# A change to a kernel

A Trainium2 kernel in raw Bass. Each change is traced through the code before it is run; then its result is given, and at the end why.

## The inputs

From the reference program:

~~~python
D_MODEL = 1024
BATCH = 1
SEQ = 512
DEPTH = 1
D_MIX = D_MODEL
HEAD_DIM = 64
GDN_HEADS = (D_MIX // 2) // HEAD_DIM
GDN_WIDTH = GDN_HEADS * HEAD_DIM
CONV_K = 4
CHUNK = 64
SWA_Q_HEADS = (D_MIX // 2) // HEAD_DIM
SWA_KV_HEADS = 2
SWA_GROUP = SWA_Q_HEADS // SWA_KV_HEADS
SWA_Q_WIDTH = SWA_Q_HEADS * HEAD_DIM
SWA_KV_WIDTH = SWA_KV_HEADS * HEAD_DIM
WINDOW = 128
BLOCK = 128
ROPE_THETA = 10000.0
N_GROUPS = 4
EXPERTS_PER_GROUP = 8
N_EXPERTS = N_GROUPS * EXPERTS_PER_GROUP
TOP_K = 2
D_EXPERT = D_MODEL // 4
EPS = 1e-6
IN_WIDTHS = (GDN_WIDTH, GDN_WIDTH, GDN_WIDTH, GDN_WIDTH, GDN_HEADS, GDN_HEADS,
             SWA_Q_WIDTH, SWA_KV_WIDTH, SWA_KV_WIDTH)
IN_WIDTH = sum(IN_WIDTHS)
MIX_OUT_WIDTH = GDN_WIDTH + SWA_Q_WIDTH
HEAD_DIM_2 = 128
HEADS_PER_GROUP = 4
DILATED_GROUPS = ((128, 1), (512, 4), (2048, 16))
N_GROUPS_2 = 3
N_ATTN_HEADS = N_GROUPS_2 * HEADS_PER_GROUP
ATTN_QKV_WIDTH = N_ATTN_HEADS * HEAD_DIM_2
BAND_BLOCK = 128
LRU_WIDTH = D_MODEL
def setup_inputs(seed=0):
    out = dict(first_inputs(seed))
    for name, value in second_inputs(seed + 1).items():
        if name != "x":
            out[name + "_2"] = value
    return out
def setup_inputs(seed=0):
    import zlib
    import numpy as np
    out = dict(_drawn_inputs(seed))
    spreads = {}
    factors = {'q_norm': 5.17,
     'k_norm': 5.405,
     'sinks': 63.76,
     'b_group': 22.529,
     'b_router': 7.832,
     'lru_b_x_2': 8.0,
     'lru_b_a_2': 8.0,
     'ffn2_norm_post_2': 3.785}
    for name, (base, spread) in spreads.items():
        noise = np.random.default_rng([zlib.crc32(name.encode()), seed]).standard_normal(out[name].shape)
        drawn = base * np.exp(spread * noise) if base else spread * noise
        out[name] = __import__('jax').numpy.asarray(drawn.astype(out[name].dtype))
    for name, factor in factors.items():
        out[name] = (out[name] * factor).astype(out[name].dtype)
    return out
~~~

## The kernel

This version passes the check below. Parts that the changes do not touch are left out, as marked.

~~~python
from contextlib import ExitStack
import numpy as np
import concourse.bass as bass
from concourse import mybir
F32 = mybir.dt.float32
F32R = mybir.dt.float32r
I32 = mybir.dt.int32
U32 = mybir.dt.uint32
BF16 = mybir.dt.bfloat16
ALU = mybir.AluOpType
ACT = mybir.ActivationFunctionType
AX_X = mybir.AxisListType.X
P = 128
T = 512
D = 1024
NT = T // P
KD = D // P
HD = 64
H = 8
NPAIR = H // 2
# ... lines 21 to 24 left out
CAP = P
# ... lines 26 to 39 left out
def constants():
# ... lines 41 to 43 left out
    parts = {
# ... lines 45 to 54 left out
    for b in (1, 2, 4, 8, 16, 32):
        parts[f"level{b}"] = ((c // b) % 2 == 1) & ((p // b) == (c // b) - 1)
    k = np.arange(2 * P)[None, :]
    rel = p + P - k
    parts["window"] = np.where((rel >= 0) & (rel < P), 0.0, -BIG)
    parts["iota"] = np.broadcast_to(c, (P, P))
    parts["before"] = (p < c)
    half = HD // 2
    parts["inv_freq"] = np.broadcast_to(
        np.power(np.float32(10000.0), -np.arange(half, dtype=np.float32) / np.float32(half)), (P, half))
    parts["tie4"] = np.broadcast_to(N_GRP - np.arange(N_GRP), (P, N_GRP))
    parts["tie8"] = np.broadcast_to(EPG - np.arange(EPG), (P, EPG))
    parts["partition"] = p
    for g, dil in enumerate(DILATIONS):
# ... lines 69 to 74 left out
        parts[f"bucket{g}"] = onehot
    q = T // DILATIONS[2]
    parts["phase16"] = np.where((p // q) == (c // q), 0.0, -BIG)
    at, where = 0, {}
    for name, a in parts.items():
# ... lines 80 to 82 left out
    return np.ascontiguousarray(np.concatenate([np.asarray(a, np.float32) for a in parts.values()], 1)), where
NAMES = [
    "x", "c", "positions", "w_ada", "b_ada", "norm_mix", "w_in", "conv_w", "a_log", "dt_bias", "gdn_out_norm",
# ... lines 86 to 92 left out
def build(nc, a, const_dram, out):
    ctx = ExitStack()
    with ctx:
        memory = ctx.enter_context(ExitStack())
        def sb(name, shape, dt=F32):
            tensors.append((name, shape))
# ... lines 99 to 102 left out
        SUCCESSOR = {
# ... lines 104 to 116 left out
            "c_diff": ("g_U", v), "c_exp": ("g_Grow", v), "attn_ready": ("g_oroot", 2), "attn_turned": ("w_turned", 1 + NPAIR),
            "attnT_ready": ("w_kT", 1), "rec_ready": ("w_qk", 1),
            "m_sigmoids": ("g_roots", 1), "l_mixed": ("g_diff", v), "l_rec": ("g_decay", v),
# ... lines 120 to 126 stand in the diff
            "wo_high": ("h_high", 80 + KD), "wo_low": ("h_low", 16 + KD), "o_turned": ("wab_loaded", 16),
            "o_high": ("qkv_taken", 12), "o_low": ("g_scaled", 1), "p1_low_dve": ("brow_stored", 48), "out1_half": ("p1_low_dve", 52),
            "x1_new": ("rows_loaded", 128),
            "g_parts": ("brow_ps", 1), "g_normed": ("brow_ready", 1), "skv_taken": ("const_loaded", 16),
# ... lines 131 to 137 stand in the diff
        def S(name):
            if name in SUCCESSOR:
                return S(SUCCESSOR[name][0])
            if name not in sems:
                sems[name] = ctx.enter_context(nc.semaphore(name))
            return sems[name]
        tally = {}
        def nxt(e, name, by=1):
            key = (str(e.engine), name)
            tally[key] = tally.get(key, before(name)) + by
            e.wait_ge(S(name), tally[key])
# ... lines 149 to 154 left out
        ident, ones, eps = con("ident"), con("ones"), con("eps")
        one = con("one")
# ... lines 157 to 162 left out
        cact = sb("cact", [P, KD])
        rows = sb("rows", [P, 256])
# ... lines 165 to 174 left out
        for name, shape in tensors[:-1] + [("hid_high", [P, HID]), ("hid_low", [P, HID]), ("between", [P, HI_AT - 2 * HID]),
                                           ("hT_high", [P, KD * T])]:
            split[name] = typed.enter_context(nc.sbuf_tensor(name + "_split", shape, F32R))
        typed.close()
        for name, shape in tensors[:-1] + [("low_end", [P, 8192]), ("expert_out", [P, 8192]), ("small_end", [P, 2616]),
                                           ("places", [P, 4096]), ("h2_low", [P, 4096])]:
            view = ctx.enter_context(nc.sbuf_tensor(name + "_moe", shape, F32R))
            split.setdefault(name, view)
        bank = [ctx.enter_context(nc.psum_tensor(f"bank{i}", [P, 512], F32)) for i in range(8)]
        def region(at, width, pattern=None, base=None, **kw):
            r = (A if base is None else base)[:, at:at + width]
            return r.rearrange(pattern, **kw) if pattern else r
        hflat = hT[:, :, :].rearrange("p k t -> p (k t)")
        ROWS = {}
        at = 0
# ... lines 190 to 193 left out
        def row(name):
            at, n = ROWS[name]
            return rows[:, at:at + n]
        SLOTS = []
        FIRST = {}
        def plan(name, sources):
            FIRST[name] = len(SLOTS)
            SLOTS.extend(sources)
        def t_slots(w, c0, c1):
            return [w[:, n:n + 256].rearrange("(k p) n -> p k n", p=P) for n in range(c0, c1, 256)]
# ... lines 204 to 208 left out
        w_ada, w_in, w_in2 = a["w_ada"][0], a["w_in"][0], a["w_in_2"][0]
# ... lines 210 to 234 left out
        P1 = list(range(FIRST["sq"], FIRST["z"] + 2))
# ... lines 236 to 238 left out
        def load(sp, first, count):
            for i in range(first, first + count):
                if i >= RING:
                    free = i - RING + 1
                    if (i - RING) in (P1[7], P1[8]):
                        free = P1[-1] + 1
                    sp.wait_ge(S("slots_used"), free)
                src = SLOTS[i]
                n = src.shape[-1]
                view = ring[:, i % RING, 0:src.shape[1] * n].rearrange("p (k n) -> p k n", n=n)
                sp.dma_start(view, src).then_inc(loaded[i % RING], 16)
# ... lines 250 to 256 left out
        wab = region(28752, KD * 16, "p (k n) -> p k n", n=16)
# ... lines 258 to 274 left out
        def sp_ada1(sp, first, count):
            for i in range(first, first + count):
                sp.dma_start(ada_w[:, i], w_ada[:, 256 * i:256 * i + 256].rearrange("(k p) n -> p k n", p=P))\
                  .then_inc(S(f"ada_loaded{i}"), 16)
        def sp_const(sp):
            sp.dma_start(K[:, n_first:n_keep], const_dram[:, n_first:n_keep]).then_inc(S("const_loaded"), 16)
# ... lines 281 to 283 left out
        def act_small(act):
            at, _ = WHERE["bucket0"]
            act.dma_start(buckets[0:33, :], const_dram[0:33, at:at + 1536]).then_inc(S("buckets_loaded"), 16)
            act.dma_start(btab[0:32, :], a["rel_bias_table_2"]).then_inc(S("buckets_loaded"), 16)
            at = 0
# ... lines 289 to 299 stand in the diff
            pe.transpose(bank[0][:, 0:120], vec1[0:120, :], ident[0:120, 0:120]).then_inc(S("vectors_turned"), 1)
            nxt(pe, "vectors2_loaded", 16 * len(VEC2))
            pe.transpose(bank[1][:, 0:88], vec2[0:88, :], ident[0:88, 0:88]).then_inc(S("vectors_turned"), 1)
# ... lines 303 to 307 left out
        def act_c(act):
            nxt(act, "columns_ready")
            at, n = col("c", VEC1)
# ... lines 311 to 345 stand in the diff
            s0, gain = (8, "norm_mix") if m0 == 0 else (32, "norm_ffn")
            at, n = col(gain, VEC1)
            dve.scalar_tensor_tensor(mod[:, s0:s0 + 8], mod[:, s0:s0 + 8], 1.0, cols1[:, at:at + n],
                                     ALU.add, ALU.mult)
            dve.drain().then_inc(S("mod_ready"), 1)
        def pe_ada2(pe, u):
            pe_ada2_turn(pe, u - 1)
            if u % 2 == 0:
                s = FIRST["ada2"] + u
                need(pe, s)
                w = slot_view(s, 256)
                for k in range(KD):
                    mm = pe.matmul(bank[7][0:1, 0:256], cact[:, k:k + 1], w[:, k, :], start=(k == 0),
                                   stop=(k == KD - 1))
                mm.then_inc(S("ada_ps"), 1)
        def act_ada2(act, u):
            if u % 2 == 0:
                nxt(act, "ada_ps")
                act.activation(ada_row[0:1, :], bank[7][0:1, 0:256], ACT.Copy).then_inc(S("ada_taken"), 1)
        def pe_ada2_turn(pe, u):
# ... lines 366 to 369 left out
            else:
                nxt(pe, "ada_acc")
            for j in range(2):
                c = slice(P * j, P * j + P)
                left, right = (ada_row[0:1, c], one[0:1, :]) if u % 2 == 0 else (ada_sum[:, u // 2 % 2, c], one)
                mm = pe.matmul(bank[7][:, 256 + 2 * u + j:257 + 2 * u + j], left, right, start=True, stop=True)
# ... lines 376 to 379 left out
        def dve_ada2_part(dve, u):
            i = u // 2
            s = FIRST["ada2"] + 2 * i + 1
            w = slot_view(s, 256)
            acc = ada_sum[:, i % 2, :]
            if u % 2 == 0:
                dve.wait_ge(loaded[s % RING], 16 * (s // RING + 1))
                if i >= 2:
                    dve.wait_ge(S("slots_used"), FIRST["ada2"] + 2 * i - 2)
                dve.tensor_scalar(acc, w[:, 0, :], cact[:, 0:1], None, ALU.mult)
            for k in range(1, 4) if u % 2 == 0 else range(4, KD):
                dve.drain()
                mm = dve.scalar_tensor_tensor(acc, w[:, k, :], cact[:, k:k + 1], acc, ALU.mult, ALU.add)
            mm.then_inc(S("ada_acc" if u % 2 else "ada_half"), 1)
        def dve_ada2(dve):
            nxt(dve, "ada_turned")
            dve_mod(dve, 16, 48, bank[7][:, 256:288])
# ... lines 397 to 402 left out
        def act_hT(act, scale, shift):
            nxt(act, "mod_ready")
            for k in range(KD):
                nxt(act, "x_turned")
                if k % 2 == 0:
                    act.activation(hT[:, k, :], bank[k][:, :], ACT.Identity, bias=shift[:, k:k + 1],
                                   scale=scale[:, k:k + 1])
                    act.drain()
                    act.activation(h_hi[:, k, :], hT[:, k, :], ACT.Copy).then_inc(S("h_high"), 1)
# ... lines 412 to 417 stand in the diff
                dve.reciprocal(ss[:, t:t + 1], rstd[:, t:t + 1])
                dve.drain()
                dve.tensor_scalar(xn[:, t, :], X[:, t, :], ss[:, t:t + 1], None, ALU.mult).then_inc(S("xn_ready"), 1)
        def dve_hT(dve, scale, shift):
            for k in range(KD):
                nxt(dve, "h_high")
                if k % 2:
                    nxt(dve, "x_turned", 2)
                    dve.tensor_scalar(hT[:, k, :], bank[k][:, :], scale[:, k:k + 1], shift[:, k:k + 1],
                                      ALU.mult, ALU.add)
# ... lines 428 to 440 stand in the diff
                mm = pe.transpose(bank[KD - 1][:, t * P:(t + 1) * P], xn1[:, t, (KD - 1) * P:KD * P], ident)
            mm.then_inc(S("x_turned"), 1)
        def pe_hT(pe):
# ... lines 444 to 453 left out
        xn1 = region(24656, 4096, "p (t n) -> p t n", n=D)
        junk1 = region(1024, D)
        convacc = region(23616, 2048, "p (b t) -> p b t", b=4)
        CONV_BANKS = (6, 7, 0, 1)
# ... lines 458 to 465 left out
        SKV, Z = FIRST["skv"], FIRST["z"]
# ... lines 467 to 476 left out
        def act_p1(act, s):
            n = SLOTS[s].shape[-1]
            act.wait_ge(loaded[s % RING], 16 * (s // RING + 1))
            if s >= Z:
                act.wait_ge(S("slots_used"), P1[7 + s - Z] + 1)
            elif s - 1 >= 4:
                old = s - 4 if s - 5 >= SKV else s - 5
                act.wait_ge(S("slots_used"), old + 1)
            if s == SKV:
                nxt(act, "wab_loaded", 16)
                act.activation(skv_hi[:, :, 256:272], wab, ACT.Copy)
            act.activation(p1_hi(s, n), slot_view(s, n), ACT.Copy).then_inc(S("p1_high"), 1)
        def p1_low(e, s, done):
            n = SLOTS[s].shape[-1]
            e.wait_ge(S("p1_high"), s + 1 + before("p1_high"))
            w = slot_view(s, n)
            parts = 1 if done == "p1_low_dve" else 4
            k = w.shape[1] // parts
            for q in range(parts):
                c = slice(q * k, q * k + k)
                i = e.tensor_tensor(p1_lo(s, n)[:, c, :], w[:, c, :], p1_hi(s, n)[:, c, :].bitcast(F32), ALU.subtract)
            if s == SKV:
                i = e.tensor_tensor(ab_lo, wab, skv_hi[:, :, 256:272].bitcast(F32), ALU.subtract)
            i.then_inc(S(done), 1)
        def need_low(pe, s):
            nxt(pe, "p1_low_dve" if s < SKV or s >= Z else "p1_low_pool")
        def pe_gemm_n(pe, s, banks, first=False):
            for half in range(2):
                need_low(pe, s + half)
# ... lines 506 to 516 stand in the diff
                mm.then_inc(S("slots_used"), 1)
        def tokens(k, t):
# ... lines 519 to 524 stand in the diff
            for t in range(NT):
                c, b = slice(t * P, (t + 1) * P), bank[2 + t]
                for k in range(KD):
# ... lines 528 to 532 left out
            for i in range(NM // 2):
                s = FIRST["qkv"] + i
# ... lines 535 to 555 left out
        def pe_z(pe):
            nxt(pe, "qkv_taken", NT)
            pe_gemm_n(pe, FIRST["z"], bank[2:6])
        def act_proj1(act):
            act.activation(g_ea, row("a_log").unsqueeze(1).broadcast_to([P, NT, H]), ACT.Exp)
            for s in range(SKV, SKV + 3):
                act_p1(act, s)
# ... lines 563 to 568 left out
            for m in range(NM):
# ... lines 570 to 572 left out
                else:
                    act.wait_ge(S("slots_used"), FIRST["qkv"] + i + 1)
# ... lines 575 to 578 left out
                if j == 0 and i < 4:
                    act_p1(act, FIRST["qkv"] + i + 2)
                if m == NM - 3:
                    act_p1(act, Z)
                if m == NM - 1:
                    act_p1(act, Z + 1)
# ... lines 585 to 605 left out
        def dve_conv1(dve, m):
            at, _ = col("conv_w", VEC1)
            acc, src = convacc[:, m % 4, :], bank[CONV_BANKS[m % 4]]
# ... lines 609 to 616 left out
        def dve_proj1(dve):
            dve.wait_ge(S("slots_used"), FIRST["sq"] + 2)
# ... lines 619 to 622 left out
            dve.wait_ge(S("slots_used"), FIRST["skv"] + 1)
# ... lines 624 to 629 left out
            for m in range(NM):
# ... lines 631 to 641 left out
                if m == 9:
                    p1_low(dve, Z, "p1_low_dve")
# ... lines 644 to 646 left out
            p1_low(dve, Z + 1, "p1_low_dve")
        def dve_z(dve):
            dve.wait_ge(S("slots_used"), FIRST["z"] + 2)
# ... lines 650 to 652 left out
        def pe_qkv(pe, g, banks):
            nxt(pe, "silu_done", 4)
            for t in range(NT):
                for m in range(4):
                    mm = pe.transpose(bank[banks[t]][:, m * P:(m + 1) * P], convT[:, 4 * g + m, t * P:(t + 1) * P],
                                      ident)
                mm.then_inc(S("qkv_turned"), 1)
        def act_qkv(act, g, banks):
            for t in range(NT):
                nxt(act, "qkv_turned")
                act.activation(qkv[:, t, 512 * g:512 * g + 512], bank[banks[t]][:, :], ACT.Copy)\
# ... lines 664 to 666 left out
        def sm(at, width, pattern=None, **kw):
# ... lines 668 to 700 left out
        def dve_swa_sums(dve):
            nxt(dve, "w_squares")
            dve.tensor_reduce(w_ss[:, :, 0:H], squares_q.rearrange("p t (h e) -> p t h e", e=HD), AX_X, ALU.add)
# ... lines 704 to 709 stand in the diff
            shape = [P, NT, HD // 2]
            dve.tensor_tensor(ang, pos_f.unsqueeze(2).broadcast_to(shape),
                              con("inv_freq").unsqueeze(1).broadcast_to(shape), ALU.mult)
# ... lines 713 to 725 left out
        def pool_p1(pool):
            for s in range(SKV, Z):
                p1_low(pool, s, "p1_low_pool")
# ... lines 729 to 744 left out
        def dve_rope(dve, t):
            half = HD // 2
            for heads, src in ((H, sq4[:, t]), (2, sk3[:, t, :].rearrange("p (h e) -> p h e", e=HD))):
# ... lines 748 to 750 left out
                x1, x2 = src[:, :, 0:half], src[:, :, half:HD]
# ... lines 752 to 783 left out
        def dve_swa_turn(dve):
            nxt(dve, "w_turned")
            for j in range(NPAIR):
                nxt(dve, "w_turned")
                dve.tensor_copy(q_T[:, j, :], bank[Q_BANKS[j]][:, :]).then_inc(S("w_qT"), 1)
# ... lines 789 to 883 left out
        def act_swa(act):
# ... lines 885 to 902 left out
            def take(n):
                act.wait_ge(S("w_values"), NPAIR * (n + 1))
                act.activation(mixed[:, n, 512:1024], bank[6][:, :], ACT.Copy).then_inc(S("w_o_taken"), 1)
# ... lines 906 to 966 left out
        def dve_gdn_gate(dve):
# ... lines 968 to 971 left out
            dve.scalar_tensor_tensor(g_g, g_s, -1.0, g_ea, ALU.mult, ALU.mult).then_inc(S("g_ready"), 1)
        def scaled(e, dst, src, by, tiles=range(NT)):
# ... lines 974 to 1011 left out
        def act_gdn_prep(act):
            act.drain()
            act.activation(squares, qkv[:, :, 0:1024], ACT.Square).then_inc(S("g_squares"), 1)
# ... lines 1015 to 1017 left out
            for c in range(2):
                for i in range(2):
                    r = slice(64 * i, 64 * i + 64)
                    src = bank[6][r, 64 + 32 * c:96 + 32 * c].rearrange("p (t j i) -> p t j i", t=NT, i=2)
                    act.activation(g_dec[r, :, c, :], src[:, :, :, i], ACT.Exp)
            act.drain().then_inc(S("g_exps"), 1)
            nxt(act, "g_ss")
            act.activation(g_r, g_ss, ACT.Sqrt, bias=eps).then_inc(S("g_roots"), 1)
        def pe_gdn_sums(pe):
# ... lines 1027 to 1030 left out
            mm.then_inc(S("g_sums"), 1)
# ... lines 1032 to 1142 left out
        def act_wo(act, i):
            act.wait_ge(loaded[wo_at(i)], 16 * ((FIRST["w_out"] + i) // RING + 1))
# ... lines 1145 to 1220 left out
        def pe_xn2(pe, t):
            for half in range(2):
# ... lines 1223 to 1226 left out
                mm.then_inc(S("x_turned"), 1)
# ... lines 1228 to 1256 left out
        def act_end_step(act, s):
# ... lines 1258 to 1263 left out
            if s == LAST + 1:
                for k in range(4):
                    nxt(act, "swa_turned")
                    act.activation(swaT_hi[:, k, :], bank[SWA_BANKS[k]][:, :], ACT.Copy).then_inc(S("swa_high"), 1)
# ... lines 1268 to 1388 left out
        def act_gdn(act, first, last):
            for s in range(first, last):
                b = b_step(s)
                if b is not None:
                    t, c = b[0], b[1] // 2
                    rc = slice(64 * c, 64 * c + 64)
                    if b[1] % 2 == 0:
                        act.wait_ge(S("g_v"), 2 * t + c + 1)
                        act.activation(vnew[rc, c, :], bank[6][rc, :], ACT.Copy).then_inc(S("g_vnew"), 1)
                    else:
                        act.wait_ge(S("g_out"), 2 * t + c + 1)
                        act.activation(mixed[rc, t, 0:512], bank[7][rc, :], ACT.Copy).then_inc(S("g_o_taken"), 1)
# ... lines 1401 to 1409 left out
                for u in units(s, L0 + 1, L0 + 4):
                    act.wait_ge(S("g_Tt"), TM_AT[u, phase(u, s) - L0] + before("g_Tt"))
                    act.activation(flat(Tm[u % 2]), bank_a(u)[:, :], ACT.Copy).then_inc(S("g_Tm"), 1)
                for u in units(s, TURN, GROW):
                    p, t = phase(u, s), u // 2
                    if p < GROW and u % 2 == 0:
# ... lines 1416 to 1418 left out
                        act.activation(flat((kT, qT)[p]), bank_a(u)[:, :], ACT.Copy).then_inc(S("g_T_even"), 1)
# ... lines 1420 to 1422 left out
                for u in units(s, L0, L0 + 4):
# ... lines 1424 to 1427 left out
                    act.activation(flat(Xs[u % 2]), bank_a(u)[:, :], ACT.Copy).then_inc(S("g_Xs"), 1)
# ... lines 1429 to 1454 left out
        def dve_gdn(dve, first, last):
            for s in range(first, last):
# ... lines 1457 to 1477 left out
                for u in units(s, TURN, X1):
# ... lines 1479 to 1491 left out
                    if p == KQ:
# ... lines 1493 to 1506 left out
                        dve.tensor_tensor(tt, four(ident), ml, ALU.subtract).then_inc(S("g_T1"), 1)
# ... lines 1508 to 1539 left out
        def dve_out1(dve, t):
            tmp = region(26728, 1024, "p (b n) -> p b n", b=2)
            for half in range(2):
# ... lines 1543 to 1545 left out
                else:
                    dve.wait_ge(S("slots_used"), FIRST["w_out"] + 4)
# ... lines 1548 to 1552 left out
        def dve_xn2(dve, t):
# ... lines 1554 to 1556 left out
            for half in range(2):
                c = slice(512 * half, 512 * half + 512)
                dve.tensor_scalar(xn2[:, t % 2, c], X[:, t, c], ss[:, t:t + 1], None, ALU.mult)\
                   .then_inc(S("xn_ready"), 1)
# ... lines 1561 to 1593 left out
        SLOTS_ = 2 * T
        xn2 = region(6144, 2048, "p (b n) -> p b n", b=2)
        h2_high = region(0, 4096, "p (t n) -> p t n", base=split["low_end"], t=NT)
        h2_low = region(0, 4096, "p (t n) -> p t n", base=split["h2_low"], t=NT)
        h2tok = region(8192, 4096, "p (t n) -> p t n", t=NT)
        iota_wide = region(12288, SLOTS_)
# ... lines 1600 to 1612 left out
        def mr(at, width, pattern=None, **kw):
# ... lines 1614 to 1641 left out
        w_row = mr(0, SLOTS_ + CAP)
# ... lines 1643 to 1652 left out
        def pe_route(pe):
# ... lines 1654 to 1687 left out
            for half in range(2):
# ... lines 1689 to 1694 left out
                mm.then_inc(S("w_row_ps"), 1)
# ... lines 1696 to 1718 left out
        def act_route(act):
# ... lines 1720 to 1728 left out
            for k in range(KD):
                nxt(act, "m_x_ps", 2 if k else 1)
                act.activation(m_xT[:, k, 0:512], bank[2 * k % 8][:, :], ACT.Copy).then_inc(S("m_x_even"), 1)
            nxt(act, "m_x_ps")
            for n in range(0, 8, 2):
                s = (2 + n) % 8
                nxt(act, "r_C_turned", 2 if n else 1)
                act.activation(m_GT[:, s, :], bank[s][:, :], ACT.Copy).then_inc(S("r_CT_even"), 1)
# ... lines 1737 to 1746 left out
        def dve_route(dve):
# ... lines 1748 to 1820 left out
            dve.tensor_tensor(r_wl, r_w, r_wh.bitcast(F32), ALU.subtract).then_inc(S("w_split"), 1)
# ... lines 1822 to 1829 left out
            i.then_inc(S("w_row"), 1)
# ... lines 1831 to 1834 left out
        def pool_route(pool):
            pool.wait_ge(S("slots_used"), FIRST["w_out"] + 4)
            for s in range(8):
                i = pool.tensor_scalar(iota_wide[:, s * P:(s + 1) * P], con("iota"), float(P * s), None, ALU.add)
            i.then_inc(S("iota_wide"), 1)
            for t in (1, 2, 3, 0):
                nxt(pool, "h2_ready")
                i = pool.tensor_tensor(h2_low[:, t, :], h2tok[:, t, :], h2_high[:, t, :].bitcast(F32), ALU.subtract)
                i.then_inc(S("h2_low"), 1)
# ... lines 1844 to 1964 left out
        ITEMS = (2 * T - 1) // CAP
# ... lines 1966 to 1997 left out
        def more(e, body):
            e.wait_ge(S("r_count"), 1)
            count = e.value_load(o_count[0:1, 0:1], min_val=0, max_val=ITEMS)
# ... lines 2001 to 2005 left out
        def sp_more(sp):
            nxt(sp, "h2_ready", NT)
            def body(n):
# ... lines 2009 to 2012 left out
                sp.wait_ge(S("w_row_ps"), 2 + before("w_row_ps"))
                sp.dma_start(o_dn, flat_rows(w_down, ex, D)).then_inc(S("o_loaded"), 16)
            more(sp, body)
        def pe_more(pe):
            def body(n):
# ... lines 2018 to 2023 left out
                pe.transpose(bank[1][:, 0:P], ident, ident).then_inc(S("o_free"), 1)
# ... lines 2025 to 2044 left out
        def pe_moe_end(pe):
# ... lines 2046 to 2053 left out
            def add(dst, half, s, t):
                left = m_GT[:, s, t * P:(t + 1) * P]
# ... lines 2056 to 2130 left out
        def sp_ffn(sp, tag):
            f = FIRST[tag]
            wg, wu = a[f"{tag}_w_gate_2"][0], a[f"{tag}_w_up_2"][0]
            def load_slot(n, it, src):
                sp.dma_start(raw(n).rearrange("p (k n) -> p k n", n=src.shape[-1]),
                             src.rearrange("(k p) n -> p k n", p=P)).then_inc(S(f"{tag}_raw{n % 3}"), 16)
# ... lines 2137 to 2153 left out
        def act_high(act, tag, n, it=0):
            act.wait_ge(S(f"{tag}_raw{n % 3}"), 32 * it + (16 * (n // 3 + 1) + before(f"{tag}_raw{n % 3}")))
            act.activation(high(n), raw(n), ACT.Copy).then_inc(S(f"{tag}_high"), 1)
# ... lines 2157 to 2161 left out
        def pool_ffn(pool, tag):
            def one(n, it=0):
# ... lines 2164 to 2181 left out
        def pe_ffn(pe, tag):
            f = FIRST[tag]
            def parts(n, cols):
# ... lines 2185 to 2238 left out
        def pe_xT(pe, t, at=ALL_BANKS):
            for half in range(2):
# ... lines 2241 to 2243 left out
                mm.then_inc(S("x_turned"), 1)
# ... lines 2245 to 2288 left out
        def act_rows_in(act, post_name, pre_name, after=None):
# ... lines 2290 to 2294 left out
        def turned_of(t, half, at=(0, 2, 4, 6)):
# ... lines 2296 to 2298 left out
        def act_squares(act, t, last):
            for half in range(2):
                if t < NT - 1 or half == 0:
                    nxt(act, "tile_done")
                else:
                    act.wait_ge(S("slots_used"), last)
# ... lines 2305 to 2316 left out
        def act_xT(act, t, at=ALL_BANKS):
            for half in range(2):
                nxt(act, "x_turned")
                act.activation(split_at(hT_hi, t, half), turned_of(t, half, at), ACT.Copy).then_inc(S("xT_high"), 1)
# ... lines 2321 to 2356 left out
        def dve_unit(dve, t):
# ... lines 2358 to 2360 left out
            for half in range(2):
                c = slice(512 * half, 512 * half + 512)
                dve.scalar_tensor_tensor(f_xn[t % 2][:, 4 * half:4 * half + 4, :],
                                         X[:, t, c].rearrange("p (k n) -> p k n", k=4), ss[:, t:t + 1],
                                         pre[:, c].rearrange("p (k n) -> p k n", k=4), ALU.mult, ALU.mult)\
                   .then_inc(S("xn_ready"), 1)
        def dve_xT(dve, t, at=ALL_BANKS):
# ... lines 2368 to 2403 left out
        brow_dram = [nc.dram_tensor(f"bias_rows{g}", (4, BIAS[g][1]), F32, kind="Internal").ap() for g in range(3)]
        rec_dram = nc.dram_tensor("attention_rows", (2, T, REC), F32, kind="Internal").ap()
        buckets = region(2048, 1536)
        btab = region(3584, 12)
        brow = region(4096, 1536, "p (g j) -> p g j", g=3)
        turned = [region(12288, 1024, "p (h k) -> p h k", h=4), region(13312, 512, "p (h k) -> p h k", h=4),
# ... lines 2410 to 2416 stand in the diff
            dve.drain().then_inc(S("brow_ready"), 1)
        def pe_bias(pe):
            nxt(pe, "buckets_loaded", 32)
            nxt(pe, "btab_ones")
            for g in range(3):
                mm = pe.matmul(bank[2 + g][0:12, :], btab[0:33, :], buckets[0:33, 512 * g:512 * g + 512],
                               start=True, stop=True)
            mm.then_inc(S("brow_ps"), 1)
        def act_bias_store(act):
            nxt(act, "brow_ready")
            for g, (w, n) in enumerate(BIAS):
                act.dma_start(brow_dram[g], brow[4 * g:4 * g + 4, g, 0:n]).then_inc(S("brow_stored"), 16)
        def act_tables(act):
            for g, (w, n) in enumerate(BIAS):
                src = bass.AP(brow_dram[g].tensor, 0, [[1, P], [n, 4], [1, w]])
                act.dma_start(turned[g], src).then_inc(S("tables_loaded"), 16)
            at, n = WHERE["phase16"]
            act.dma_start(phase16, const_dram[:, at:at + n]).then_inc(S("tables_loaded"), 16)
        def dve_tables(dve):
            nxt(dve, "tables_loaded", 64)
# ... lines 2437 to 2440 left out
        MIX = FIRST["q0"]
        N_MIX = FIRST["ffn2"] - MIX
        XR, GL0, LRU, ATTN, GL1, YR, REC_W, OUT2 = (FIRST[n] - MIX for n in ("xr", "gl0", "lru", "attn", "gl1", "yr", "rec", "w_out2"))
        SPLIT = [n for n in range(N_MIX) if not LRU <= n < GL1]
        QKV_SLOTS = XR
        def sp_mix(sp):
            for n in range(N_MIX):
                sp.wait_ge(S("slots_used"), MIX + n - 2)
                src = SLOTS[MIX + n]
                cols = src.shape[-1]
                sp.dma_start(raw(n)[:, 0:src.shape[1] * cols].rearrange("p (k n) -> p k n", n=cols), src)\
# ... lines 2452 to 2468 left out
        def pe_split_t(pe, dst, w, j, hi, lo, ready=None):
            for k in range(KD):
                if ready == "hT_low":
                    rest_low(pe, k)
                elif ready is not None:
# ... lines 2474 to 2492 left out
        DUNITS = [(0, n, hs, max(n - 1, 0), P if n == 0 else 2 * P) for n in range(NT) for hs in ((0, 1), (2, 3))]
# ... lines 2494 to 2501 left out
        def record(u):
            g, i, hs, k0, w = DUNITS[u]
            return comb[0][:, i, :] if g == 0 else rec[:, i, :]
        def pe_scores(pe, u):
            g, i, hs, k0, w = DUNITS[u]
# ... lines 2507 to 2512 left out
        def pe_p_turn(pe, u):
            g, i, hs, k0, w = DUNITS[u]
# ... lines 2515 to 2518 left out
        def pe_values(pe, u):
            g, i, hs, k0, w = DUNITS[u]
# ... lines 2521 to 2572 left out
        def exps(act, u):
            g, i, hs, k0, w = DUNITS[u]
# ... lines 2575 to 2580 left out
        def turned_copy(act, u):
            g, i, hs, k0, w = DUNITS[u]
# ... lines 2583 to 2595 left out
        def act_mix(act):
            mix_high(act, 1)
            act_coefficients(act)
            for n in range(GL0):
                mix_high(act, n + 2)
                for j in range(2):
# ... lines 2602 to 2610 left out
                    else:
# ... lines 2612 to 2615 left out
                        act.activation(l_in[:, j, 3:3 + T], bank[j][:, :], ACT.Copy).then_inc(S(f"d_taken{j}"), 1)
# ... lines 2617 to 2632 left out
            for n in range(YR, REC_W):
                mix_high(act, n + 2)
                for j in range(2):
# ... lines 2636 to 2640 left out
                    act.activation(rec_hi[:, m, :], l_r(m), ACT.Copy).then_inc(S("rec_high"), 1)
# ... lines 2642 to 2657 left out
        def dve_scores(dve, u):
            g, i, hs, k0, w = DUNITS[u]
# ... lines 2660 to 2675 left out
        def dve_outputs(dve, u):
            g, i, hs, k0, w = DUNITS[u]
# ... lines 2678 to 2740 left out
        def pool_mix(pool):
            for n in range(N_MIX):
                if n in SPLIT and n < N_MIX - 1:
                    mix_low(pool, n)
                for step in (2 * n - 4, 2 * n - 3):
# ... lines 2746 to 2748 left out
                    g, i, hs, k0, w = DUNITS[u]
# ... lines 2750 to 2825 left out
        merged_hi.append(region(10240, T, base=split["hid_high"]))
# ... lines 2827 to 2984 left out
        def sp_out(sp):
            nxt(sp, "x_new", 3 * NT)
            for t in range(NT):
                nxt(sp, "x_new")
                sp.dma_start(out[t * P:(t + 1) * P, :], X[:, t, :]).then_inc(S("out_stored"), 16)
            sp.wait_ge(S("out_stored"), 16 * NT + before("out_stored"))
        block = ctx.enter_context(nc.Block())
        def c1(i):
            return mod[:, i:i + 8]
        @block.sync
# ... lines 2995 to 3004 stand in the diff
            sp_moe(sp)
            sp.wait_ge(S("gu_used"), N_EXP)
            sp.wait_ge(S("dn_used"), N_EXP)
            sp_ffn(sp, "ffn1")
            sp_mix(sp)
            sp_ffn(sp, "ffn2")
            sp_out(sp)
        @block.scalar
# ... lines 3013 to 3029 stand in the diff
            act_swa_turn(act)
            act_swa(act)
            act_gdn(act, 2, N_STEP)
            act_router_weights(act)
            nxt(act, "mod_ready")
            act_norm2(act, c1(32), c1(24))
# ... lines 3036 to 3043 left out
            act_rows_in(act, "ffn1_norm_post_2", "mix_norm_pre_2", FIRST["ffn1"] + 2 * NPAIRS)
            act_between(act, FIRST["ffn1_down"] + NPAIRS, "mix")
# ... lines 3046 to 3048 left out
            act_between(act, FIRST["w_out2"] + 4, "ffn2")
            act_ffn(act, "ffn2")
            act_rows_in(act, "ffn2_norm_post_2", None, FIRST["ffn2"] + 2 * NPAIRS)
            act_last(act, FIRST["ffn2_down"] + NPAIRS)
        @block.tensor
# ... lines 3054 to 3064 stand in the diff
            pe_qkv(pe, 2, V_BANKS)
            pe_swa_turn(pe)
# ... lines 3067 to 3081 left out
            for t in (2, 3):
                pe_xT(pe, t)
            all_low(pe)
# ... lines 3085 to 3099 stand in the diff
            dve_gdn_prep(dve)
            dve_z(dve)
            dve_swa_turn(dve)
            dve_swa(dve)
            dve_gdn(dve, 3, N_STEP)
            dve_norm2(dve, c1(32), c1(24))
# ... lines 3106 to 3143 left out
~~~

## The check

Each version is built for the chip and then run in the instruction-level simulator with its race detector on. The run must end, and the outputs must be finite and agree with the reference within bounds. A version can fail by a data race, a semaphore race, a deadlock, NaN or inf, wrong values, a read of memory that it has not written, or a refusal by the build. The simulator fills memory that was never written with NaN and refuses most reads of bytes that still belong to an earlier tile.

## Change 1, to the kernel above

~~~diff
--- before.py
+++ after.py
@@ -120,7 +120,7 @@
             "rec_high": ("w_squares", 1),
             "rest_low": ("btab_ones", 1),
             "rest_raw1": ("sq_taken", 1), "rest_raw2": ("proj1_done", 1), "m_merged": ("g_G", 1), "ada_taken": ("conv_in", 12), "ada_acc": ("vectors_turned", 2),
-            "h2_low": ("g_squares", 1), "w_split": ("g_ready", 1), "w_row_ps": ("g_sums", 1), "w_row": ("w_qT", NPAIR), "iota_wide": ("ada_sums", 5),
+            "h2_low": ("g_squares", 1), "w_split": ("g_ready", 1), "w_row_ps": ("g_sums", 1), "w_row": ("w_qT", NPAIR), "iota_wide": ("ada_sums", 4),
             "p1_high": ("x_loaded", 64), "tile_done": ("p1_high", 75), "m_high": ("r_wexp", 1), "m_low": ("r_taken", 1), "xT_high": ("g_MT", 8), "hT_low": ("g_X1", 8),
             "p1_low_pool": ("buckets_loaded", 32), "swa_turned": ("p1_low_pool", 39), "swa_high": ("qkvT_ps", 6), "swa_low": ("positions_loaded", 16),
             "h_high": ("vectors_loaded", 80), "h_low": ("ident_loaded", 16),
@@ -131,7 +131,7 @@
             "g_beta": ("vectors2_loaded", 128), "g_Tt": ("silu_done", 12), "g_Tm": ("qkv_turned", 12), "ada_turned": ("conv_done", 12), "ffn2_high": ("ffn1_high", 33), "ffn2_low": ("ffn1_low", 33),
             "ffn1_raw0": ("ada_loaded0", 16), "ffn1_raw1": ("ada_loaded1", 16), "ffn1_raw2": ("ada_loaded2", 16),
             "ffn2_raw0": ("ada_loaded3", 16), "ffn2_raw1": ("ada_loaded4", 16), "ffn2_raw2": ("ada_loaded5", 16),
-            "out_stored": ("ada_loaded6", 16), "tables_loaded": ("ada_loaded7", 16), "g_exps": ("ada1_ps", 1),
+            "out_stored": ("ada_loaded6", 16), "tables_loaded": ("ada_loaded7", 16), "g_exps": ("ada1_ps", 6), "ada_half": ("ada1_taken", 5),
         }
         def before(name):
             return SUCCESSOR[name][1] if name in SUCCESSOR else 0
@@ -289,11 +289,11 @@
             for name, n in VEC2:
                 act.dma_start(vec2[at:at + n, :], chunked(a[name], n)).then_inc(S("vectors2_loaded"), 16)
                 at += n
-        def act_rows(act):
+        def sp_rows(sp):
             for name, (at, n) in ROWS.items():
                 src = a[name][0:1, :].broadcast_to([P, n])
-                act.dma_start(rows[:, at:at + n], src).then_inc(S("rows_loaded"), 16)
-            act.dma_start(wab, w_in[:, 2048:2064].rearrange("(k p) n -> p k n", p=P)).then_inc(S("wab_loaded"), 16)
+                sp.dma_start(rows[:, at:at + n], src).then_inc(S("rows_loaded"), 16)
+            sp.dma_start(wab, w_in[:, 2048:2064].rearrange("(k p) n -> p k n", p=P)).then_inc(S("wab_loaded"), 16)
         def pe_small(pe):
             nxt(pe, "ident_loaded", 16)
             nxt(pe, "vectors_loaded", 16 * len(VEC1))
@@ -311,35 +311,56 @@
             act.activation(cact[:, :], cols1[:, at:at + n], ACT.Silu).then_inc(S("cact_ready"), 1)
         ada_w = region(6144, 16384, "p (i k n) -> p i k n", i=8, n=256)
         ada_acc = region(22528, 2048, "p (i n) -> p i n", i=8)
-        ADA_PE = (0, 3, 5)
-        def pe_ada1(pe, first, count):
-            for i in range(first, first + count):
-                if i in ADA_PE:
-                    if i == 0:
-                        nxt(pe, "cact_ready")
-                    pe.wait_ge(S(f"ada_loaded{i}"), 16)
-                    for j in range(2):
-                        for k in range(KD):
-                            mm = pe.matmul(bank[7][:, 2 * i + j:2 * i + j + 1], ada_w[:, i, k, j * P:(j + 1) * P],
-                                           cact[:, k:k + 1], start=(k == 0), stop=(k == KD - 1))
-                else:
-                    nxt(pe, "ada_sums")
-                    for j in range(2):
-                        mm = pe.matmul(bank[7][:, 2 * i + j:2 * i + j + 1], ada_acc[:, i, j * P:(j + 1) * P],
-                                       one, start=True, stop=True)
-            if first + count == 8:
-                mm.then_inc(S("ada1_ps"), 1)
-        def dve_ada1(dve, slots):
-            for i in slots:
-                if i == 1:
-                    nxt(dve, "cact_ready")
-                dve.wait_ge(S(f"ada_loaded{i}"), 16)
-                dve.tensor_scalar(ada_acc[:, i], ada_w[:, i, 0], cact[:, 0:1], None, ALU.mult)
-                for k in range(1, KD):
-                    dve.drain()
-                    mm = dve.scalar_tensor_tensor(ada_acc[:, i], ada_w[:, i, k], cact[:, k:k + 1], ada_acc[:, i],
-                                                  ALU.mult, ALU.add)
-                mm.then_inc(S("ada_sums"), 1)
+        ada1_row = region(29680, 256)
+        def pe_ada1_row(pe, i):
+            if i == 0:
+                nxt(pe, "cact_ready")
+            pe.wait_ge(S(f"ada_loaded{i}"), 16)
+            last = KD if i < 7 else KD // 2
+            for k in range(last):
+                mm = pe.matmul(bank[7][0:1, 0:256], cact[:, k:k + 1], ada_w[:, i, k, :], start=(k == 0),
+                               stop=(k == last - 1))
+            mm.then_inc(S("ada1_ps"), 1)
+        def act_ada1(act):
+            nxt(act, "ada1_ps")
+            act.activation(ada1_row[0:1, :], bank[7][0:1, 0:256], ACT.Copy).then_inc(S("ada1_taken"), 1)
+        def pe_ada1_cols(pe, i):
+            parts = []
+            if i % 2 == 0 or i == 7:
+                nxt(pe, "ada1_taken")
+                parts.append((ada1_row[0:1, :], one[0:1, :]))
+            if i % 2:
+                nxt(pe, "ada_sums")
+                parts.append((ada_acc[:, i, :], one))
+            for j in range(2):
+                for n, (left, right) in enumerate(parts):
+                    mm = pe.matmul(bank[7][:, 256 + 2 * i + j:257 + 2 * i + j], left[:, j * P:(j + 1) * P], right,
+                                   start=(n == 0), stop=(n == len(parts) - 1))
+            return mm
+        def pe_ada1(pe):
+            for t, (row_block, sums) in enumerate(((0, ()), (2, (1,)), (4, (3,)))):
+                pe_ada1_row(pe, row_block)
+                pe_turn1(pe, t)
+                pe_ada1_cols(pe, row_block)
+                for i in sums:
+                    pe_ada1_cols(pe, i)
+            pe_turn1(pe, NT - 1)
+            pe_ada1_cols(pe, 5)
+            pe_ada1_row(pe, 6)
+            pe_ada1_cols(pe, 6)
+            pe_ada1_row(pe, 7)
+            pe_ada1_cols(pe, 7).then_inc(S("ada1_ps"), 1)
+        def dve_ada1(dve, i):
+            k0 = 0 if i < 7 else KD // 2
+            if i == 1:
+                nxt(dve, "cact_ready")
+            dve.wait_ge(S(f"ada_loaded{i}"), 16)
+            dve.tensor_scalar(ada_acc[:, i], ada_w[:, i, k0], cact[:, k0:k0 + 1], None, ALU.mult)
+            for k in range(k0 + 1, KD):
+                dve.drain()
+                mm = dve.scalar_tensor_tensor(ada_acc[:, i], ada_w[:, i, k], cact[:, k:k + 1], ada_acc[:, i],
+                                              ALU.mult, ALU.add)
+            mm.then_inc(S("ada_sums"), 1)
         def dve_mod(dve, m0, m1, sums):
             dve.tensor_tensor(mod[:, m0:m1], sums, cols1[:, m0:m1], ALU.add)
             dve.drain()
@@ -412,6 +433,8 @@
                 else:
                     act.activation(h_hi[:, k, :], bank[k][:, :], ACT.Identity, bias=shift[:, k:k + 1],
                                    scale=scale[:, k:k + 1]).then_inc(S("h_high"), 1)
+                if k == 3:
+                    act_p1(act, 1)
         def dve_xn(dve, xn):
             for t in range(NT):
                 nxt(dve, "rms_ready")
@@ -428,13 +451,14 @@
                     dve.drain()
                 dve.tensor_tensor(h_lo[:, k, :], hT[:, k, :], h_hi[:, k, :].bitcast(F32), ALU.subtract)\
                    .then_inc(S("h_low"), 1)
-        def pe_turn1(pe):
-            for t in range(NT):
-                nxt(pe, "xn_ready")
-                for k in range(KD - 1):
-                    mm = pe.transpose(bank[k][:, t * P:(t + 1) * P], xn1[:, t, k * P:(k + 1) * P], ident)
-                    if t == NT - 1:
-                        mm.then_inc(S("x_turned"), 1)
+                if k == 5:
+                    p1_low(dve, 1, "p1_low_dve")
+        def pe_turn1(pe, t):
+            nxt(pe, "xn_ready")
+            for k in range(KD - 1):
+                mm = pe.transpose(bank[k][:, t * P:(t + 1) * P], xn1[:, t, k * P:(k + 1) * P], ident)
+                if t == NT - 1:
+                    mm.then_inc(S("x_turned"), 1)
         def pe_turn1_last(pe):
             nxt(pe, "mod_ready")
             for t in range(NT):
@@ -506,11 +530,11 @@
                 w = (p1_hi(s + half, 512), p1_lo(s + half, 512))
                 for i in range(4):
                     k = 4 * half + i
-                    if first and k == 0:
-                        nxt(pe, "h_low", 4)
-                    elif first and k >= 4:
+                    if first and k >= NT:
                         nxt(pe, "h_low")
                     for t in range(NT):
+                        if first and k == 0:
+                            nxt(pe, "h_low")
                         c = slice(t * P, (t + 1) * P)
                         mm = three(pe, banks[t][:, :], (h_hi[:, k, c], h_lo[:, k, c]), [x[:, i, :] for x in w],
                                    k == 0, k == KD - 1)
@@ -519,6 +543,7 @@
             return hT[:, k, t * P:(t + 1) * P]
         def pe_proj1(pe):
             pe_gemm_n(pe, FIRST["sq"], bank[0:4], True)
+            nxt(pe, "const_loaded", 16)
             nxt(pe, "sq_taken")
             need_low(pe, SKV)
             lo = p1_lo(SKV, 256)
@@ -704,6 +729,7 @@
             dve.tensor_reduce(w_ss[:, :, H:NW], squares_k.rearrange("p t (h e) -> p t h e", e=HD), AX_X, ALU.add)\
                .then_inc(S("w_ss"), 1)
         def dve_angles(dve):
+            nxt(dve, "const_loaded", 16)
             nxt(dve, "positions_loaded", 16)
             dve.tensor_copy(pos_f, pos_i)
             dve.drain()
@@ -2410,7 +2436,6 @@
                   region(13824, 512, "p (h k) -> p h k", h=4)]
         phase16 = Pd[:, 0, 0:P]
         def dve_bias(dve):
-            dve.memset(btab[32:33, :], 1.0).then_inc(S("btab_ones"), 1)
             nxt(dve, "brow_ps")
             for g in range(3):
                 dve.tensor_copy(brow[0:12, g, :], bank[2 + g][0:12, :])
@@ -2995,10 +3020,14 @@
         def _(sp):
             sp_small(sp)
             sp_x(sp)
-            sp_ada1(sp, 0, 8)
+            sp_ada1(sp, 0, 6)
+            load(sp, 0, 1)
+            sp_ada1(sp, 6, 2)
+            load(sp, 1, 1)
             sp_const(sp)
+            sp_rows(sp)
             sp_positions(sp)
-            load(sp, 0, FIRST["ada2"])
+            load(sp, 2, FIRST["ada2"] - 2)
             load(sp, FIRST["ada2"], MOE_AT - FIRST["ada2"])
             sp_moe_first(sp)
             sp_more(sp)
@@ -3013,17 +3042,17 @@
         def _(act):
             act_small(act)
             act_c(act)
-            act_rows(act)
-            act_bias_store(act)
             nxt(act, "x_loaded", 16 * NT)
             act_norm(act, junk1)
+            act_bias_store(act)
+            for i in range(3):
+                act_ada1(act)
             nxt(act, "brow_stored", 48)
+            act_p1(act, 0)
+            for i in range(2):
+                act_ada1(act)
+            act_hT(act, c1(8), c1(0))
             nxt(act, "rows_loaded", 16 * len(ROWS))
-            act.wait_ge(S("x_turned"), 1)
-            act.wait_ge(S("ada_sums"), 2)
-            for s in (0, 1):
-                act_p1(act, s)
-            act_hT(act, c1(8), c1(0))
             act_proj1(act)
             act_gdn_prep(act)
             act_qkv(act, 2, V_BANKS)
@@ -3054,11 +3083,8 @@
         def _(pe):
             pe_small(pe)
             pe_bias(pe)
-            pe_ada1(pe, 0, 1)
-            pe_turn1(pe)
-            pe_ada1(pe, 1, 7)
+            pe_ada1(pe)
             pe_turn1_last(pe)
-            nxt(pe, "const_loaded", 16)
             pe_proj1(pe)
             pe_z(pe)
             nxt(pe, "g_exps")
@@ -3085,15 +3111,17 @@
             pe_ffn(pe, "ffn2")
         @block.vector
         def _(dve):
+            dve.memset(btab[32:33, :], 1.0).then_inc(S("btab_ones"), 1)
             dve_small(dve)
             dve_bias(dve)
             nxt(dve, "x_loaded", 16 * NT)
             dve_xn(dve, xn1)
-            dve_ada1(dve, (1, 2, 4, 6, 7))
-            for s in (0, 1):
-                p1_low(dve, s, "p1_low_dve")
-            nxt(dve, "ada1_ps")
-            dve_mod(dve, 0, 16, bank[7][:, 0:16])
+            for i in (1, 3, 5):
+                dve_ada1(dve, i)
+            p1_low(dve, 0, "p1_low_dve")
+            dve_ada1(dve, 7)
+            nxt(dve, "ada1_ps", 6)
+            dve_mod(dve, 0, 16, bank[7][:, 256:272])
             dve_hT(dve, c1(8), c1(0))
             nxt(dve, "rows_loaded", 16 * len(ROWS))
             dve_proj1(dve)
~~~

### Trace

1. Hunks in order.
 - `SUCCESSOR`: `iota_wide` base 5→4, `g_exps` base 1→6, and a new `ada_half` on `ada1_taken`, base 5.
 - `act_rows` becomes `sp_rows`.
 - The ada1 stage is rewritten: row matmuls into `bank[7][0:1, 0:256]`, `ada1_row` at 29680..29936, columns in `bank[7][:, 256:272]`, and DVE sums for slots 1, 3, 5 and half of 7.
 - `act_hT` calls `act_p1(act, 1)` after k=3. `dve_hT` calls `p1_low(dve, 1, ...)` after k=5.
 - `pe_turn1` takes t. `pe_gemm_n` waits on `h_low` per t at k=0.
 - The PE `const_loaded` wait moves behind the sq GEMM, and `dve_angles` gains its own.
 - The `btab` memset moves to the head of DVE. The SP, ACT, PE and DVE main lists are reordered.

2. Counts.
 - `ada1_ps`: rows 0, 2, 4, 6, 7 give 5 and the last `.then_inc` gives 6. ACT waits for 1..5 (3+2 calls), and DVE waits with `nxt(dve, "ada1_ps", 6)`. `g_exps` base 6 agrees.
 - `ada1_taken`: 5 increments. PE waits in cols 0, 2, 4, 6, 7, which is 5.
 - `ada_sums`: DVE slots 1, 3, 5, 7 give 4. PE waits in cols 1, 3, 5, 7. `iota_wide` base 4 agrees.

3. Can shared semaphores mix? `ada_half` is incremented by DVE in ada2, on a queue where DVE has already waited for `ada1_ps` 6. PE reached that value only after its fifth `ada1_taken` wait. `g_exps` comes from ACT after its `mod_ready` wait, which follows DVE's wait for 6. The second row increment of `ada1_ps` follows cols(0), which waited for `ada1_taken` 1, so ACT's wait for 1 is already past. No mixing is visible.

4. Deadlock, run by hand.
 - PE: row 0 (`cact_ready`, `ada_loaded0`), then turn 0 (`xn_ready`), then cols(0), which waits for `ada1_taken` 1.
 - ACT reaches that after `act_norm` and `act_bias_store`. The latter needs `brow_ready`, which DVE gives from `dve_bias` before its xn work. `pe_bias` needs `btab_ones`, now the first DVE instruction.
 - Middle: ACT's `act_p1(act, 0)` needs `ada1_ps` 3. PE gets there with `ada_sums` 1, which DVE gives before it blocks in `p1_low(dve, 0, ...)`.
 - Last: cols(5) needs `ada_sums` 3, also before that block. Row 6 and row 7 are taken by ACT's two later calls. Cols(7) needs `ada_sums` 4, from DVE after `p1_low` 0. ACT's p1 does not depend on it, so the chain ends.

5. Bank 7. While ACT reads the row, PE issues only `pe_turn1` into banks 0..6, or waits. Every next write to bank 7 comes after a `ada1_taken` wait in cols(row_block). After row 4 come cols(4), cols(3), turn 3, cols(5), row 6, and ACT's third read is finished by cols(4). DVE reads 256:272 after increment 6, and `pe_turn1_last` writes bank 7 only after `nxt(pe, "mod_ready")`. No collision.

6. Do the row matmuls' starts spoil the columns? The Trainium skill's PSUM page says a first matmul clears written bits over the bank in the touched quadrants, not data. Columns of earlier i are finished sums and keep their data. In cols(7), each j runs n=0 with start and n=1 without, back to back. The j=1 start comes after j=0 is complete. Row group k=0..7 is contiguous. The sums are right.

7. Values. Row 7 uses `last = KD // 2`, k=0..3; DVE's `k0 = 4` covers 4..7. Slots 0, 2, 4, 6 are whole on PE and 1, 3, 5 whole on DVE. Column 256+2i+j matches the old 2i+j shifted by 256, and `bank[7][:, 256:272]` has 16 columns for `mod[:, 0:16]`. The operands `ada1_row[0:1, ...]` and `one[0:1, :]` have K=1 and start at partition 0, the form ada2 uses. `one` was already read there before `const_loaded`.

8. `ada1_row` reuse: ACT's write n+1 waits for a row increment that PE issues behind cols n. The TensorE page states that matmuls complete in program order, so the reads are done. Columns 29680..29936 lie past `xn1` (end 28752), `wab` (end 28880) and `ada_acc` (end 24576). Other users of that range, and the size of `A`, are in left-out lines.

9. Removed ACT waits: `x_turned` 1 and `ada_sums` 2 guarded `act_p1` 0 and 1. They implied that slots 0, 1, 2 were consumed. Now `ada1_ps` 3 implies rows 0, 2, 4, and cols(1) before row 4 implies slot 1. All three are covered for p1_hi(0). p1_hi(1) is written after `mod_ready`, when all eight are consumed.

10. `p1_low` 0 on DVE used to follow DVE's slots 1, 2, 4, 6, 7. It now follows 1, 3, 5 on its own queue and 0, 2, 4 through `p1_high` 65. Does p1_lo(0) touch slots 6 or 7? The layout is left out, so this remains open and is not counted as a fault. `p1_low` 1 is behind `mod_ready`.

11. `p1_high` starts at 64 on `x_loaded`. ACT's first increment follows `ada1_ps` 3, hence DVE's `ada_sums` 1 and its x wait. `p1_low_dve` starts at 48 on `brow_stored`. ACT waits for 48 before `act_p1` 0, and DVE increments only after `p1_high`. Both are ordered.

12. The sq GEMM writes bank t at k=0 after `h_low` t+1. For even k ACT reads `bank[k]` and drains before `h_high`, and DVE waits for that. For odd k DVE also reads the bank, drains, and increments `h_low` later. Bank t is therefore free. k=1..3 are covered by the fourth wait, and k=4..7 wait for 5..8. The second half needs `p1_low_dve` 2, given after DVE's k=5, which needs ACT's p1(1) placed after k=3. No cycle.

13. Constants. PE now waits after the sq GEMM, so `slots_used` at sq+2 no longer implies `const_loaded`. `dve_angles` reads `inv_freq` and now waits itself. `skv_taken` shares the semaphore from 16. Its PE-side source, the skv slot, follows PE's wait for 16. The call site of `dve_angles` and the incrementing line are left out; nothing printed contradicts the order.

14. `sp_rows` has no waits. `rows` and `wab` keep their counts of `16 * len(ROWS)` and 16. ACT waits for rows before `act_proj1`, whose `row("a_log")` is its first printed use. `act_p1` at SKV waits for `wab`. The moved memset writes only partition 32 of `btab`, disjoint from the DMA's 0:32.

15. Weighing: no printed line gives a fault. The riskiest new access is p1's earlier write over ada slots. The hi half is closed by `nxt(act, "ada1_ps")` reaching 3, while the lo half rests on an unseen layout. A race there, or on `ada1_row`, is the main remaining risk. The forecast is a pass.

Verdict before the run: it passes the check (chance of passing: 77 in 100).

### Result

The version passed the check. It also gave the right result on a Trainium2 chip.

## Why change 1 passed

A near version failed with a data race:

~~~text
PsumBankConflict: PSUM bank conflict (core 0): PE WRITE(bank1) and the earlier Activation READ(bank1) both use PSUM bank 1, partitions 0-31, and nothing orders them: the earlier instruction is Activation instruction #31 and engine PE is only synchronized with Activation instructions through #30.
Prior Instruction I-591 : ACT Activation wait:S[x_turned]>=2 out=[dt.float32r@hid_low_split_set+5632:[[11264, 128], [1, 512]]] in=[dt.float32@bank1_set:[[512, 128], [1, 512]], dt.float32@mod_set+1:[[48, 128], [1, 1]], dt.float32@mod_set+9:[[48, 128], [1, 1]], 0] func=ActivationFunctionType.Identity  update:S[vectors_loaded]++1
[cut]
~~~

From that version to this one:

~~~diff
--- before.py
+++ after.py
@@ -531,7 +531,9 @@
                 for i in range(4):
                     k = 4 * half + i
-                    if first:
+                    if first and k >= NT:
                         nxt(pe, "h_low")
                     for t in range(NT):
+                        if first and k == 0:
+                            nxt(pe, "h_low")
                         c = slice(t * P, (t + 1) * P)
                         mm = three(pe, banks[t][:, :], (h_hi[:, k, c], h_lo[:, k, c]), [x[:, i, :] for x in w],
~~~

The easiest place to break is the first k of the sq GEMM. It writes `banks[t]` for banks 0 to 3 while `act_hT` and `dve_hT` still take the turned x out of `bank[k]`.

The old code waited for four `h_low` at once. The new code puts `if first and k == 0: nxt(pe, "h_low")` inside the t loop, so bank t is written only after `h_low` t+1. DVE gives that increment after its `h_high` wait for k = t, so it orders both ACT's and DVE's reads of the bank. `if first and k >= NT` then takes increments 5 to 8 for k = 4 to 7.

The near version had one wait per k. At k = 0 it had seen only the first `h_low`, yet it went on to banks 1, 2 and 3. Its message names this pair: a PE write of bank1 against ACT's read of bank1, with PE synchronized through ACT #30 and the read being #31. The operands `mod_set+1` and `mod_set+9` match shift and scale at k = 1.

The message supplies the ordering rule. The PSUM page agrees that two engines on one bank and quadrant must be kept apart, and reports a hardware error otherwise.

The trace in hindsight. The forecast was right. Step 12 decided it: bank t waits for `h_low` t+1, even and odd k both have their reader closed, and the last four waits recount to 5 through 8. The counts of step 2 also hold: `ada1_ps` 6, `ada1_taken` 5, `ada_sums` 4. Steps 8, 10 and 13 leaned on left-out lines: other users of `ada1_row`'s columns, where p1_lo(0) lies, and where `dve_angles` is called. The pass shows that the checker found no race in any of them. The trace did not examine where the earlier `load(sp, 0, 1)` lands; the ring's place is left out, and the pass covers that as well.

To carry over. When one wait for several increments is spread over a nested loop, check that each iteration's first write to a PSUM bank follows the increment that covers the last reader of that same bank, not merely the increment for the operand being read.
